# A change to a kernel

A Trainium2 kernel in raw Bass. Each change is traced through the code before it is run; then its result is given, and at the end why.

## The inputs

From the reference program:

~~~python
D_MODEL = 1024
BATCH = 1
SEQ = 256
DEPTH = 2
N_A_LAYERS = DEPTH // 2
N_B_LAYERS = DEPTH - N_A_LAYERS
EPS = 1e-6
NEG_INF = -1e30
GDN_QK_HEADS = 8
GDN_V_HEADS = 16
GDN_HEAD_DIM = 128
GDN_QK_DIM = GDN_QK_HEADS * GDN_HEAD_DIM
GDN_V_DIM = GDN_V_HEADS * GDN_HEAD_DIM
GDN_CONV_DIM = 2 * GDN_QK_DIM + GDN_V_DIM
GDN_IN_DIM = GDN_CONV_DIM + GDN_V_DIM + 2 * GDN_V_HEADS
GDN_CONV_WIDTH = 4
GDN_CHUNK = 64
SWA_Q_HEADS = 16
SWA_KV_HEADS = 4
SWA_GROUP = SWA_Q_HEADS // SWA_KV_HEADS
SWA_HEAD_DIM = 64
SWA_WINDOW = 128
SWA_BLOCK = 128
REL_BUCKETS = 32
REL_MAX_DISTANCE = 128
D_FF = 2816
FFN_CONV_WIDTH = 3
DEPTH_2 = 1
CHUNK = 64
Q_BLOCK = 128
GLA_HEADS = 4
GLA_DK = 128
GLA_DV = 256
GLA_LOWRANK = 16
GLA_GATE_TEMP = 16.0
MLA_HEADS = 8
MLA_Q_LORA = 384
MLA_KV_LORA = 256
MLA_NOPE = 128
MLA_ROPE = 64
MLA_V = 128
ROPE_THETA = 10000.0
D_FF_2 = ((8 * D_MODEL // 3 + 255) // 256) * 256
NORM_EPS = 1e-6
D_IN = sum(IN_SPLITS)
GLA_WIDTH = GLA_HEADS * GLA_DV
def setup_inputs(seed=0):
    out = dict(first_inputs(seed))
    for name, value in second_inputs(seed + 1).items():
        if name != "x":
            out[name + "_2"] = value
    return out
def setup_inputs(seed=0):
    import zlib
    import numpy as np
    out = dict(_drawn_inputs(seed))
    spreads = {}
    factors = {'kv_norm_w': 6.245,
     'b_norm_w': 8.0,
     'b_sinks': 15.092,
     'gla_norm_2': 27.816,
     'q_norm_2': 8.0,
     'kv_norm_2': 8.0,
     'b_gate_2': 8.0,
     'post_mix_norm_2': 3.307,
     'pre_ffn_norm_2': 3.408,
     'post_ffn_norm_2': 49.477,
     'b_a2_2': 3.87}
    for name, (base, spread) in spreads.items():
        noise = np.random.default_rng([zlib.crc32(name.encode()), seed]).standard_normal(out[name].shape)
        drawn = base * np.exp(spread * noise) if base else spread * noise
        out[name] = jnp.asarray(drawn.astype(out[name].dtype))
    for name, factor in factors.items():
        out[name] = (out[name] * factor).astype(out[name].dtype)
    return out
~~~

## The kernel

This version passes the check below. Parts that the changes do not touch are left out, as marked.

~~~python
from contextlib import ExitStack
import numpy as np
import concourse.bass as bass
from concourse import mybir
F32 = mybir.dt.float32
F32R = mybir.dt.float32r
I32 = mybir.dt.int32
ALU = mybir.AluOpType
ACT = mybir.ActivationFunctionType
AX = mybir.AxisListType
P = 128
SEQ, NT = 256, 2
D, KD = 1024, 8
UNIT = 1024
RING = 6
EPS = 1e-6
BIG = 1e30
# ... lines 18 to 20 left out
FF, NF = 2816, 22
AH, AHD = 16, 64
GH, GDV = 4, 256
# ... lines 24 to 34 left out
UNITS = _n
# ... lines 36 to 43 left out
NCOLS = _n
# ... lines 45 to 58 left out
def build(nc, x, stream, cols, tabs, rows, w_a2, rel_table, positions, out, band_scratch):
    with ExitStack() as ctx:
# ... lines 61 to 64 left out
        def sems(stage, names):
            return Named(**{n: sem(f"{stage}_{n}") for n in names.split()})
        raw = sb("raw", [P, RING, UNIT])
        whi = sb("whi", [P, RING, UNIT], F32R)
        wlo = sb("wlo", [P, RING, UNIT], F32R)
        xpair = sb("xpair", [P, 16, 2 * SEQ], F32R)
        xhi, xlo = xpair[:, :, 0:SEQ], xpair[:, :, SEQ:2 * SEQ]
        fhi = sb("fhi", [P, 4, SEQ], F32R)
        flo = sb("flo", [P, 4, SEQ], F32R)
        rbc = sb("rbc", [P, SEQ])
        resid = sb("resid", [P, NT, D])
        scr = sb("scr", [P, NT, D])
        col = sb("col", [P, NCOLS])
# ... lines 78 to 80 left out
        small = sb("small", [P, 48])
        stat = sb("stat", [P, 72])
# ... lines 83 to 93 left out
        ps = [ctx.enter_context(nc.psum_tensor(f"bank{b}", [P, 512], F32)) for b in range(6)]
# ... lines 95 to 102 left out
        ident, ones, tri = tabv("ident"), tabv("ones"), tabv("tri")
        landed = [sem(f"landed{s}") for s in range(RING)]
        hi_ready, lo_ready, unit_done = sem("hi_ready"), sem("lo_ready"), sem("unit_done")
# ... lines 106 to 126 left out
        def three(out_ap, a_hi, a_lo, b_hi, b_lo, start, stop):
            nc.tensor.matmul(out_ap, a_hi, b_hi, start=start, stop=False)
            nc.tensor.matmul(out_ap, a_hi, b_lo, start=False, stop=False)
            return nc.tensor.matmul(out_ap, a_lo, b_hi, start=False, stop=stop)
# ... lines 131 to 136 left out
        def pairs_still(pe, n, bank, on_the_way=None, at=0):
# ... lines 138 to 161 left out
        def tokens_still(pe, n, banks, slots, width, ah, al, first, last, halves_first=False, bank_done=None):
# ... lines 163 to 177 left out
        def half_still(pe, n, h, slot, first, last=False):
# ... lines 179 to 194 left out
        dve_link = chain(nc.vector, "dve_chain")
        act_link = chain(nc.scalar, "act_chain")
        root_tmp = sb("root_tmp", [P, 32])
# ... lines 198 to 204 left out
        def inverse_root_of_one(dve, y, w, n, eps, tmp, done=None):
# ... lines 206 to 211 left out
        TURNS = {"a": [("a_norm", 0)], "ffn0": [("ffn0_norm", 0)], "b": [("kv_norm", 0), ("b_norm", 8)],
# ... lines 213 to 216 left out
        RAW = {"ffn0": 0, "b": 1, "ffn1": 2, "mix": 3, "ffn2": 4}
# ... lines 218 to 226 left out
        def keep_clock(pe, bank, n):
            for _ in range(n // 4):
                pe.matmul(bank[:], ident, tab[:, 0:512], start=True, stop=True)
            for _ in range(n % 4):
                pe.matmul(bank[:, 0:P], ident, ident, start=True, stop=True)
        def split_of(key, copy=0):
            return lambda k: TB[key].split + 8 * copy + k + 1
        def hi_of(act, key, copy, k):
            name, slot = TURNS[key][copy]
# ... lines 236 to 238 left out
            act.activation(xhi[:, slot + k, :], turn_bank(key, k // 2)[:, k % 2 * SEQ:k % 2 * SEQ + SEQ],
                           ACT.Copy, scale=weight_of(name, k)).then_inc(TR.hi, 1)
        def lo_of(dve, key, copy, k):
            name, slot = TURNS[key][copy]
            dve.wait_ge(TR.hi, split_of(key, copy)(k | 1))
            dve.scalar_tensor_tensor(xlo[:, slot + k, :], turn_bank(key, k // 2)[:, k % 2 * SEQ:k % 2 * SEQ + SEQ],
                                     weight_of(name, k), xhi[:, slot + k, :].bitcast(F32), ALU.mult,
                                     ALU.subtract).then_inc(TR.lo, 1)
        NORMS = {k: i for i, k in enumerate(["a", "ffn0", "b", "ffn1", "final", "mix", "post_mix",
                                             "ffn2", "post_ffn"])}
# ... lines 249 to 255 stand in the diff
        def square(act, key, i, src, junk):
            c = 8 * NORMS[key] + i
            act.activation(junk, src, ACT.Square, accum_out=stat[:, c:c + 1]).then_inc(squares, 1)
        def root_dve(dve, key, pad, done=None, first=None):
            b, n = 8 * NORMS[key], NORMS[key]
            y, w, tmp = root_of(key), pad[:, 0:2], pad[:, 2:4]
            dve.wait_ge(squares, 4 * n + 4)
            for t in range(NT):
                ins = dve.tensor_scalar(w[:, t:t + 1], stat[:, b + t:b + t + 1], stat[:, b + 2 + t:b + 3 + t],
                                        -0.5 / D, ALU.add, ALU.mult)
            dve_link(ins)
            if first is not None:
                for t in range(NT):
                    c = root_of(first)[:, t:t + 1]
                    ins = dve.tensor_scalar(w[:, t:t + 1], w[:, t:t + 1], c, c, ALU.mult, ALU.mult)
                dve_link(ins)
            dve_link(dve.tensor_scalar(w, w, -0.5 * EPS, None, ALU.add))
            dve_link(dve.tensor_scalar(y.bitcast(I32), w.bitcast(I32), -0.5,
# ... lines 274 to 283 left out
        def raw_act(act, key, norm, last, junk=scr, beside=None):
# ... lines 285 to 341 left out
        def half_both(pe, n, bank, t, k):
            pe.wait_ge(TR.lo, TB["ffn2"].split + 8 * t + k + 1)
            pe.wait_ge(lo_ready, n.u + 1)
            w, own, last = slice(k * P, k * P + P), slice(t * P, t * P + P), t == 1 and k == KD - 1
# ... lines 346 to 348 left out
        def halves_still(pe, units, outs):
# ... lines 350 to 356 left out
            for k in range(KD):
# ... lines 358 to 360 left out
                for n, o in zip(units, outs):
                    mm = half_both(pe, n, o, 1, k)
                    if k == KD - 1:
                        mm.then_inc(unit_done, 1)
        def half_root_dve(dve, key, t, pad):
            b, y, w, tmp = 8 * NORMS[key], root_of(key)[:, t:t + 1], pad[:, 0:1], pad[:, 1:2]
            dve.wait_ge(squares, 4 * NORMS[key] + 2 * t + 2)
            dve_link(dve.tensor_scalar(w, stat[:, b + t:b + t + 1], stat[:, b + 2 + t:b + 3 + t], -0.5 / D, ALU.add, ALU.mult))
            dve_link(dve.tensor_scalar(w, w, -0.5 * EPS, None, ALU.add))
            dve_link(dve.tensor_scalar(y.bitcast(I32), w.bitcast(I32), -0.5,
                                       float(0x5F3759DF - 0x400000 - 0x40000000), ALU.mult, ALU.add))
            for _ in range(3):
                dve_link(dve.scalar_tensor_tensor(tmp, w, y, y, ALU.mult, ALU.mult))
# ... lines 374 to 379 stand in the diff
                tok = slice(t * P, t * P + P)
                for n, slot in zip(units, slots):
                    pe.wait_ge(lo_ready, n.u + 1)
                    mm = three(ACC[t][h], ah[:, slot, tok], al[:, slot, tok], whi[:, n.s, cols], wlo[:, n.s, cols],
                               False, n is units[1])
                    if i == 3:
# ... lines 386 to 391 stand in the diff
                if k in (2, 3):
                    turn_pair(pe, key, k)
                pe.wait_ge(TR.lo, split_of(key)(k))
                for n, o in zip(units, outs):
                    pe.wait_ge(lo_ready, n.u + 1)
                    w = slice(k * P, k * P + P)
                    if key == "b":
                        mm = three(o, whi[:, n.s, w], wlo[:, n.s, w], xhi[:, k, :], xlo[:, k, :], k == 0, k == KD - 1)
                    else:
                        mm = both(o, whi[:, n.s, w], wlo[:, n.s, w], k, k == 0, k == KD - 1)
                    if k == KD - 1:
                        mm.then_inc(unit_done, 1)
        def bcast_root(pe, key, norm, bank):
            pe.wait_ge(RS.root, RAW[key] + 1)
            for t in range(NT):
                mm = pe.matmul(bank[:, t * P:t * P + P], root_of(norm)[:, t:t + 1].broadcast_to([P, P]), ident,
                               start=True, stop=True)
            mm.then_inc(RS.bcast, 1)
        FS = sems("ffn", "low summed scaled first tap conv silu act hi lo")
# ... lines 411 to 419 left out
        ACC = [[ps[0][:], ps[1][:]], [ps[2][:], ps[3][:]]]
        def ffn_unit(f, j, i, what):
            b = BASE[f"ffn{f}"]
            if what == "down":
                return unit(b + (3 * j + 6 if j < NF - 5 else 2 * NF + j), 2 * i)
            half = 0 if what == "gate" else 1
            return unit(b + half + (2 * j if j < 2 else 3 * j - 2 if j < NF - 2 else 3 * j - 3 if j == NF - 2 else 3 * j - 4), 2 * i)
        FKEY = ("ffn0", "ffn1", "ffn2")
        def ffn_pe(pe, f, conv, next_key=None):
# ... lines 429 to 442 left out
            def down(j, i, first=False):
# ... lines 444 to 446 left out
            first_tile = [ffn_unit(f, 0, 0, what) for what in ("gate", "val")], [ffn_bank(0, 0), ffn_bank(0, 1)]
            if key == "ffn2":
# ... lines 449 to 453 left out
            pe.wait_ge(RS.copied, RAW[key] + 1)
            down(0, 0, first=True)
            with pe.Fori(0, 4) as i:
                for j in (3, 4, 5, 6):
                    up(j, i)
                    down(j - 2, i)
            up(19, 0)
            up(20, 0)
            up(21, 0)
            down(17, 0)
# ... lines 464 to 471 stand in the diff
                act.wait_ge(unit_done, n.u + 1)
                if j >= 1:
                    act.wait_ge(s.summed, 2 * (before + j - 1 + 4 * i) + half + 1)
                act.activation(ffn_low[:, half, :], ffn_bank(j, half)[:, SEQ:2 * SEQ], ACT.Copy).then_inc(s.low, 1)
            def first_tap(j, i, half, dst):
                tile, src = j + 4 * i, ffn_bank(j, half)[:, 0:SEQ]
                act.wait_ge(s.scaled, 2 * (before + tile) + half + 1)
                if j >= 2:
                    act.wait_ge(s.act, before + tile - 1)
                if conv:
                    act.activation(dst[:, j % 2, :], src, ACT.Identity, bias=colv(f"bias{f}", tile + half * NF),
                                   scale=colv(f"conv{f}", 88 + tile + half * NF)).then_inc(s.first, 1)
                else:
                    act.activation(dst[:, j % 2, :], src, ACT.Silu).then_inc(s.silu, 1)
            def high_part(j, i):
                act.wait_ge(s.act, before + j + 4 * i + 1)
                if j >= 4:
                    act.wait_ge(unit_done, ffn_unit(f, j - 4, i, "down").u + 1)
                act.activation(fhi[:, j % 4, :], ffn_product(j), ACT.Copy).then_inc(s.hi, 1)
            def tile_of(j, i):
# ... lines 492 to 499 left out
                if conv:
                    first_tap(j, i, 1, ffn_v)
                    act.wait_ge(s.conv, 2 * (before + j + 4 * i) + 1)
# ... lines 503 to 566 left out
        CV = sems("conv", "root bcast root_copied scaled first conv silu square turned copied_k")
# ... lines 568 to 583 left out
        band = sb("band", [P, 384])
# ... lines 585 to 650 left out
        def qk_pe(pe):
# ... lines 652 to 657 left out
            mm.then_inc(unit_done, 1)
            for b in range(16):
                if b == 3:
                    pe.wait_ge(GT.copied, 1)
                if b >= 4:
                    pe.wait_ge(CV.conv, b - 3)
                if b == 0:
                    n = unit(BASE["qk"])
                    pe.wait_ge(FIRST.lo, 1)
                    for k in range(KD):
# ... lines 668 to 670 left out
                        mm = three(proj_bank(0)[:, 0:SEQ], whi[:, n.s, w], wlo[:, n.s, w], xhi[:, k, :], xlo[:, k, :],
                                   k == 0, k == KD - 1)
                    mm.then_inc(unit_done, 1)
                else:
                    weights_still(pe, unit(BASE["qk"] + b), [proj_bank(b)[:, 0:SEQ]], KD, 0)
                if b == 0:
                    pe.wait_ge(GT.copied, 1)
                    for t in range(NT):
                        mm = pe.transpose(ps[7][:, t * 32:t * 32 + 32], cba[0:32, t * P:t * P + P], ident[0:32, 0:32])
                    mm.then_inc(GT.ba, 1)
                    pe.wait_ge(CV.root, 1)
                    for t in range(NT):
                        mm = pe.matmul(ps[6][:, t * P:t * P + P], root_of("a")[:, t:t + 1].broadcast_to([P, P]), ident,
                                       start=True, stop=True)
                    mm.then_inc(CV.bcast, 1)
                if b == 6:
# ... lines 687 to 693 stand in the diff
                    pe.wait_ge(IN.band, 1)
                    pe.matmul(ps[7][:, 0:32], tri, gsc[:, G * 32:G * 32 + 32], start=True, stop=True)
                    pe.matmul(ps[7][:, 32:64], ones, gsc[:, G * 32:G * 32 + 32], start=True,
                              stop=True).then_inc(GT.cum, 1)
                if b == 3:
                    turn_block(pe, 0)
                if b >= 3:
                    turn_block(pe, b - 2)
        def conv_scaled(dve, b):
            dve.wait_ge(unit_done, (BASE["qk"] + b if b < 16 else BASE["v"] + b - 16) + 1)
            bank = proj_bank(b)[:, 0:SEQ]
            dve.tensor_tensor(bank, bank, rbc[:], ALU.mult).then_inc(CV.scaled, 1)
        def conv_first(act, b):
# ... lines 707 to 711 left out
            act.activation(cy[:, b % 2, :], proj_bank(b)[:, 0:SEQ], ACT.Copy,
                           scale=colv("conv_a", 96 + b)).then_inc(CV.first, 1)
        def conv_taps(dve, b):
# ... lines 715 to 722 left out
            ins.then_inc(CV.conv, 1)
# ... lines 724 to 732 left out
        def sum_squares(act, b):
            act.wait_ge(CV.turned, b + 1)
            for t in range(NT):
# ... lines 736 to 738 left out
                act.activation(csq, turn_bank_of(b)[:, t * P:t * P + P], ACT.Square,
                               accum_out=gsc[:, c:c + 1]).then_inc(CV.square, 1)
# ... lines 741 to 760 left out
        def scratch(bank, i, n=16):
            return bank[:, i * 32:i * 32 + n].rearrange("p (t g) -> p t g", t=NT)
        def key_roots(dve):
            w, tmp, rk = (scratch(ps[7], i) for i in (2, 3, 4))
# ... lines 765 to 774 left out
        def query_roots(dve):
            w, tmp = (scratch(ps[4], i) for i in range(2))
# ... lines 777 to 866 left out
        def z_act(act):
            act.wait_ge(GT.cum_copied, 1)
            def decays(g):
                act.wait_ge(DN.sums, g + 1)
                for i in range(4):
                    ins = act.activation(DA[:, 4 * g + i, :], ps[6 + g % 2][:, i * P:i * P + P], ACT.Exp,
                                         bias=scalar(NGC, i // 2, 2 * g + i % 2))
# ... lines 874 to 897 left out
            def silu_z(c, order=(0, 1)):
                for t in order:
                    act.activation(ZS[:, t, c * 512:c * 512 + 512], z_bank(c, t)[:], ACT.Silu,
                                   scale=root_of("a")[:, t:t + 1]).then_inc(DN.z_silu, 1)
            for u in range(3, 12):
                refill(act, BASE["z"] + u)
                if u == 4:
                    act.wait_ge(DN.w_made, 1)
                    act.activation(TN[0:32, :, 32:64], ones[0:32, 0:32].unsqueeze(1).broadcast_to([32, 32, 32]), ACT.Copy,
                                   scale=0.0).then_inc(DN.cleared, 1)
# ... lines 908 to 919 left out
        def solve_dve(dve):
# ... lines 921 to 944 left out
            for j in range(1, 31):
                n = 31 - j
                tmp = outer[:, 0:n * j].rearrange("p (a b) -> p a b", a=n)
# ... lines 948 to 1122 left out
        def delta_act(act):
            def first_values(g):
                act.wait_ge(DN.vn1p, g + 1)
                for i, dst in ((V1D, VN_STATE), (RK2B, VN_OUT)):
                    for r in range(2):
                        ins = act.activation(dst[:, r * P:r * P + P], ps[4][:, r * P:r * P + P], ACT.Copy,
                                             scale=scalar(i, 0, 2 * g + r))
# ... lines 1130 to 1135 left out
            def query_states(g):
                act.wait_ge(DN.r2, g + 1)
                for r in range(2):
                    ins = act.activation(S1[:, r * P:r * P + P], ps[6][:, SEQ + r * P:SEQ + r * P + P], ACT.Copy,
                                         scale=scalar(EGC, 1, 2 * g + r))
                ins.then_inc(DN.qs, 1)
            def second_values(g):
                act.wait_ge(DN.vn2p, g + 1)
                for r in range(2):
                    ins = act.activation(VN_OUT[:, r * P:r * P + P], ps[4][:, r * P:r * P + P], ACT.Copy,
                                         scale=scalar(RK2B, 1, 2 * g + r))
# ... lines 1147 to 1305 left out
        SW = sems("swa", "bias rows cleared copied copied_v")
# ... lines 1307 to 1392 left out
        def swa_act(act):
# ... lines 1394 to 1402 left out
            def exps(b):
                act.wait_ge(AT.maxed, b + 1)
                for r in range(2):
                    for t, own in enumerate((slice(0, P + 1), slice(P + 1, 386))):
                        ins = act.activation(SP[b % 2][:, r, own], SP[b % 2][:, r, own], ACT.Exp, scale=-1.0,
                                             bias=att(0, AH)[:, 2 * b + r, t:t + 1], accum_out=att(1, AH)[:, 2 * b + r, t:t + 1])
# ... lines 1409 to 1435 left out
        def swa_dve(dve):
# ... lines 1437 to 1446 left out
            def maxima(b):
# ... lines 1448 to 1450 left out
                for r in range(2):
                    for t, own in enumerate((slice(0, P + 1), slice(P + 1, 386))):
                        j = 2 * b + r
                        ins = dve.tensor_tensor_reduce(SP[b % 2][:, r, own], ps[4 + r][:, own],
                                                       bias_[:, j, t:t + (P + 1, SEQ + 1)[t]], 1.0, BIG, ALU.add, ALU.min,
                                                       accum_out=att(0, AH)[:, j, t:t + 1])
# ... lines 1457 to 1480 left out
        MX = sems("mix", "w_a2 row_gate row_post row_ffn copied fed la_made la_x la_ln la suffix decays kdec "
                  "c_squares c_ready c_turned c_hi c_lo gates_in sigmoid kv state o o_squares gated uq_copied up_copied "
                  "keys_turned roped ogla_bank ya_used omla_half mixed")
# ... lines 1484 to 1501 left out
        row_ffn, _t = carve(_t, D)
# ... lines 1503 to 1507 left out
        junk, _t = carve(0, NT, D)
# ... lines 1509 to 1512 left out
        OSQ, CSQ = att_stat[:, 32:48], att_stat[:, 64:72]
# ... lines 1514 to 1701 left out
        def block2_act(act):
# ... lines 1703 to 1729 left out
            for i, (src, width) in enumerate(((CQ, QL), (CKV, KVL))):
                for t in range(NT):
                    act.activation(LX[:, t, 0:width], src[:, t, :], ACT.Square,
                                   accum_out=CSQ[:, 2 * i + t:2 * i + t + 1]).then_inc(MX.c_squares, 1)
# ... lines 1734 to 1738 left out
            def chunk(c):
                name = CHUNKS[c]
                last = BASE[name[:-1]] + int(name[-1]) * 4 + 3
# ... lines 1742 to 1756 left out
            for t, h, cols in BANKS:
                act.activation(resid[:, t, cols], scr[:, t, cols], ACT.Copy,
                               scale=root_of("final")[:, t:t + 1]).then_inc(rescaled, 1)
# ... lines 1760 to 1765 left out
            for n, (bank, name, ks, slot) in enumerate(((4, "q_norm", (0, 1), 8), (5, "q_norm", (2,), 10),
                                                        (6, "kv2_norm", (0, 1), 11))):
                act.wait_ge(MX.c_turned, n + 1)
                for i, k in enumerate(ks):
                    act.activation(xhi[:, slot + i, :], ps[bank][:, i * SEQ:i * SEQ + SEQ], ACT.Copy,
                                   scale=colv(name, k)).then_inc(MX.c_hi, 1)
            chunk(4)
            def squares_of(t):
                act.wait_ge(MX.o, t + 1)
                for h in range(GH):
                    own = slice(h * GDV, h * GDV + GDV)
                    ins = act.activation(OG[:, t, own], ps[4 + h // 2][:, h % 2 * GDV:h % 2 * GDV + GDV], ACT.Square,
                                         accum_out=OSQ[:, t * GH + h:t * GH + h + 1])
# ... lines 1779 to 1843 left out
            def mixed_square(n):
                t, h, cols = HALVES[n]
                if n < 3:
                    act.wait_ge(RS.bank, 3 * RAW["ffn2"] + n + 1)
                else:
                    act.wait_ge(unit_done, BASE["ffn2"])
                b, c = 8 * NORMS["post_mix"], 2 * h + t
                act.activation(junk[:, t, cols], ACC[t][h], ACT.Square, accum_out=stat[:, b + c:b + c + 1]).then_inc(squares, 1)
            def added_square(n):
                t, h, cols = HALVES[n]
                act.wait_ge(RS.added, 4 * RAW["ffn2"] + n + 1)
                b, c = 8 * NORMS["ffn2"], 2 * h + t
                act.activation(scr[:, t, cols], resid[:, t, cols], ACT.Square, accum_out=stat[:, b + c:b + c + 1]).then_inc(squares, 1)
# ... lines 1857 to 1868 left out
            added_square(0)
            added_square(1)
            for k in range(KD):
                half_hi(act, 1, k)
            added_square(2)
            added_square(3)
            for k in (6, 7):
# ... lines 1876 to 1890 stand in the diff
            root_dve(dve, "mix", ps[7], first="final")
            dve.tensor_tensor(root_of("mix"), root_of("mix"), root_of("final"), ALU.mult).then_inc(RS.root, 1)
            dve.wait_ge(RS.copied, RAW["mix"] + 1)
            dve.wait_ge(unit_done, BASE["x"] + 1)
            dve.tensor_tensor(XB, ps[4][:, 0:SEQ], rbc[:], ALU.mult).then_inc(MX.fed, 1)
            for h in range(GH):
                dve.wait_ge(unit_done, BASE["gq"] + h + 1)
                dve.scalar_tensor_tensor(GQT[:, h, :], ps[(5, 6, 0, 1)[h]][:, 0:SEQ], float(P) ** -0.5, rbc[:],
# ... lines 1899 to 1914 left out
            dve.wait_ge(MX.copied, 6)
            dve.tensor_tensor(GK, GK, LX, ALU.mult).then_inc(MX.kdec, 1)
            dve.wait_ge(IN.sin, 2)
# ... lines 1918 to 1957 left out
            def gated(t):
                y, w, tmp = OSQ[:, 8 + t * GH:8 + t * GH + GH], ps[7][:, 0:GH], ps[7][:, GH:2 * GH]
# ... lines 1960 to 2041 left out
            for half in range(2):
# ... lines 2043 to 2051 left out
                for t in range(NT):
                    dve.tensor_tensor(GA[:, t, cols], GA[:, t, cols], ACC[t][half], ALU.add).then_inc(MX.mixed, 1)
# ... lines 2054 to 2056 left out
            def weighted(n):
                t, h, cols = HALVES[n]
                dve.wait_ge(squares, 4 * NORMS["post_mix"] + n + 1)
                dve_link(dve.tensor_tensor(ACC[t][h], ACC[t][h], row_post[:, cols], ALU.mult))
            def add_scaled(n):
                t, h, cols = HALVES[n]
                x = resid[:, t, cols]
                dve.scalar_tensor_tensor(x, ACC[t][h], root_of("post_mix")[:, t:t + 1], x, ALU.mult, ALU.add).then_inc(RS.added, 1)
            weighted(0)
            half_root_dve(dve, "post_mix", 0, ps[4])
            add_scaled(0)
            weighted(1)
# ... lines 2069 to 2071 left out
            weighted(2)
            half_root_dve(dve, "post_mix", 1, ps[0])
            add_scaled(2)
            weighted(3)
            add_scaled(3)
            for k in range(KD):
                half_lo(dve, 1, k)
            root_dve(dve, "ffn2", ps[1], RS.root)
            ffn_dve(dve, 2, False)
            dve.wait_ge(MX.row_ffn, 16)
# ... lines 2082 to 2120 stand in the diff
        posi = area[:, _o:_o + SEQ].bitcast(I32)
        H0, H1 = slice(0, 512), slice(512, D)
        def load_start(sp):
            sp.dma_start(resid[:, 0, :], x[0:P, :]).then_inc(IN.x0, 16)
            sp.dma_start(resid[:, 1, H0], x[P:SEQ, H0]).then_inc(IN.x1, 16)
            sp.dma_start(raw[:, 0, 0:BA], stream[0][:, 0:BA]).then_inc(landed[0], 16)
            sp.dma_start(resid[:, 1, H1], x[P:SEQ, H1]).then_inc(IN.x1_rest, 16)
            load_unit(sp, unit(1))
            sp.dma_start(col[:], cols).then_inc(IN.cols, 16)
            load_unit(sp, unit(2))
            load_unit(sp, unit(3))
            sp.dma_start(tab[:, P:NTABS], tabs[:, P:NTABS]).then_inc(IN.tabs, 16)
            load_unit(sp, unit(4))
            load_unit(sp, unit(5))
        def load_parameters(act):
            act.dma_start(tab[:, 0:P], tabs[:, 0:P]).then_inc(IN.ident, 16)
            act.dma_start(first_col[:], cols[:, COL["a_norm"]:COL["a_norm"] + KD]).then_inc(IN.a_norm, 16)
            act.dma_start(small[:], rows["small"].broadcast_to([P, 48])).then_inc(IN.small, 16)
            act.dma_start(rel[0:32, :], rel_table).then_inc(IN.rel, 16)
        def band_out(act):
            act.wait_ge(IN.band, 1)
            act.dma_start(band_scratch, band[0:16, :].unsqueeze(1).broadcast_to([16, P, 384])).then_inc(IN.band_out, 16)
        def rope_act(act):
            for n, dst in enumerate((sinT, cosT)):
                act.wait_ge(IN.angle, n + 1)
                act.activation(dst[:], dst[:], ACT.Sin).then_inc(IN.sin, 1)
        def start_pe(pe):
            pe.wait_ge(IN.warm, 1)
            for _ in range(WARM):
                pe.matmul(ps[3][:, 0:384], band[:, 0:P], band[:], start=True, stop=True)
            pe.wait_ge(IN.ident, 16)
# ... lines 2152 to 2154 left out
            for k in range(KD):
                if k % 4 == 0:
                    pe.wait_ge((IN.x1, IN.x1_rest)[k // 4], 16)
                pe.transpose(ps[k][:, P:SEQ], resid[:, 1, k * P:k * P + P], ident).then_inc(TR.turned, 1)
        def start_act(act):
            load_parameters(act)
            act.wait_ge(IN.warm, 2)
            act.preload_act_table_set("natural_log_exp_and_others")
            act.wait_ge(landed[0], 16)
            act.activation(whi[:, 0, 0:BA], raw[:, 0, 0:BA], ACT.Copy).then_inc(hi_ready, 1)
            act.wait_ge(IN.a_norm, 16)
            for k in range(KD):
                act.wait_ge(TR.turned, k + 1)
                act.activation(xhi[:, k, :], ps[k][:, 0:SEQ], ACT.Copy, scale=first_col[:, k:k + 1]).then_inc(TR.hi, 1)
            act.wait_ge(landed[1], 16)
            act.activation(whi[:, 1, H0], raw[:, 1, H0], ACT.Copy).then_inc(FIRST.hi, 1)
            act.activation(whi[:, 1, H1], raw[:, 1, H1], ACT.Copy).then_inc(hi_ready, 1)
            round_unit(act, unit(2))
            act.wait_ge(IN.x1, 16)
            square(act, "a", 1, resid[:, 1, H0], scr[:, 1, H0])
            act.wait_ge(IN.x1_rest, 16)
            square(act, "a", 3, resid[:, 1, H1], scr[:, 1, H1])
            round_unit(act, unit(3))
            act.wait_ge(IN.small, 16)
            act.activation(small[:, 16:32], small[:, 16:32], ACT.Exp).then_inc(GT.rates, 1)
            gates_copy(act)
            round_unit(act, unit(4))
            act.wait_ge(CV.bcast, 1)
            act.activation(rbc[:], ps[6][:, 0:SEQ], ACT.Copy).then_inc(CV.root_copied, 1)
# ... lines 2184 to 2191 stand in the diff
            for n, cols_ in ((0, H0), (2, H1)):
                dve.tensor_tensor_reduce(scr[:, 0, cols_], resid[:, 0, cols_], resid[:, 0, cols_], 1.0, 0.0, ALU.mult, ALU.add,
                                         accum_out=stat[:, n:n + 1]).then_inc(squares, 1)
            dve.wait_ge(IN.a_norm, 16)
            for k in range(KD):
                dve.wait_ge(TR.hi, k + 1)
                dve.scalar_tensor_tensor(xlo[:, k, :], ps[k][:, 0:SEQ], first_col[:, k:k + 1], xhi[:, k, :].bitcast(F32),
                                         ALU.mult, ALU.subtract).then_inc(TR.lo, 1)
            dve.wait_ge(FIRST.hi, 1)
            dve.tensor_tensor(wlo[:, 1, H0], raw[:, 1, H0], whi[:, 1, H0].bitcast(F32), ALU.subtract).then_inc(FIRST.lo, 1)
            dve.wait_ge(TR.lo, 6)
            root_dve(dve, "a", ps[5], CV.root)
# ... lines 2204 to 2206 left out
            dve.tensor_tensor(col[:, c:c + 8], col[:, c:c + 8], col[:, COL["final_col"]:COL["final_col"] + 8],
                              ALU.mult)
        def rope_angles(dve):
# ... lines 2210 to 2213 left out
            dve.wait_ge(IN.pos, 16)
            dve_link(dve.tensor_copy(ang, posi))
            dve_link(dve.tensor_scalar(ang, ang, colv("inv_freq"), None, ALU.mult))
            for dst, quarter in ((sinT, 0.0), (cosT, 0.25)):
                dve_link(dve.tensor_scalar(first, ang, float(0.5 / np.pi), quarter, ALU.mult, ALU.add))
# ... lines 2219 to 2223 left out
                dve.tensor_scalar(dst[:], rest, -limit, None, ALU.max).then_inc(IN.angle, 1)
                dve.wait_ge(IN.angle, 1 if quarter == 0.0 else 2)
        out_done = sem("out_done")
        block = ctx.enter_context(nc.Block())
        @block.sync
        def _(sp):
            load_start(sp)
            with sp.Fori(1, UNITS // RING) as i:
                for k in range(RING):
# ... lines 2233 to 2243 stand in the diff
        def _(pool):
            ahead = BASE["cq"] + RING - 2
            own = ahead // RING
            pool.wait_ge(lo_ready, 1)
            pool.wait_ge(hi_ready, 2)
            pool.wait_ge(FIRST.lo, 1)
            pool.tensor_tensor(wlo[:, 1, H1], raw[:, 1, H1], whi[:, 1, H1].bitcast(F32), ALU.subtract).then_inc(lo_ready, 1)
# ... lines 2251 to 2258 left out
            for n, (t, h, cols) in enumerate(BANKS):
                pool.wait_ge(RS.added, 4 * RAW["mix"] + n + 1)
                pool.tensor_tensor(scr[:, t, cols], resid[:, t, cols], row_final[:, cols], ALU.mult).then_inc(RS.weighted, 1)
            for k in range(ahead, (own + 1) * RING):
                rest_of_unit(pool, unit(k))
            with pool.Fori(own + 1, UNITS // RING) as i:
                for k in range(RING):
# ... lines 2266 to 2274 stand in the diff
            qk_act(act)
            band_out(act)
            z_act(act)
            delta_act(act)
            raw_act(act, "ffn0", "ffn0", BASE["ffn0"] - 1)
            copy_root(act, "ffn0", ps[1][:, 0:SEQ])
            ffn_act(act, 0, True, lambda tile: swa_load(act, tile))
# ... lines 2282 to 2319 left out
def t5_buckets(dist):
    n = np.maximum(dist, 0)
    nf = np.maximum(n, 1).astype(np.float32)
    scale = np.float32(np.log(128 / 16))
# ... lines 2324 to 2352 left out
def lay_out(a):
# ... lines 2354 to 2365 left out
    up, down = f["ffn_w_up"], f["ffn_w_down"]
# ... lines 2367 to 2402 left out
    cols = np.concatenate([c[name].astype(np.float32) for name, _ in COLS], 1)
# ... lines 2404 to 2424 left out
~~~

## The check

Each version is built for the chip and then run in the instruction-level simulator with its race detector on. The run must end, and the outputs must be finite and agree with the reference within bounds. A version can fail by a data race, a semaphore race, a deadlock, NaN or inf, wrong values, a read of memory that it has not written, or a refusal by the build. The simulator fills memory that was never written with NaN and refuses most reads of bytes that still belong to an earlier tile.

## Change 1, to the kernel above

~~~diff
--- before.py
+++ after.py
@@ -249,7 +249,8 @@
         squares, rescaled = sem("squares"), sem("rescaled")
         HALVES = [(t, h, slice(h * 512, h * 512 + 512)) for t in range(NT) for h in range(2)]
         BANKS = [(t, h, slice(h * 512, h * 512 + 512)) for h in range(2) for t in range(NT)]
-        RS = sems("resid", "bank added weighted root bcast copied shrunk finished")
+        RS = sems("resid", "bank added weighted root bcast copied lifted finished")
+        END = sems("end", "sqrt")
         def root_of(key):
             b = 8 * NORMS[key]
             return stat[:, b + 4:b + 6]
@@ -374,6 +375,8 @@
                 dve_link(dve.scalar_tensor_tensor(y, tmp, 1.5, y, ALU.add, ALU.mult))
         def last_two_still(pe, units, slots, ah, al, order=BANKS, next_key=None):
             for i, (t, h, cols) in enumerate(order):
+                if i == 3 and not next_key:
+                    break
                 if i == 3 and next_key:
                     turn_pair(pe, next_key, 0)
                     turn_pair(pe, next_key, 1)
@@ -386,6 +389,13 @@
                         mm.then_inc(unit_done, 1)
                 if i < 3:
                     mm.then_inc(RS.bank, 1)
+        def last_bank_by_quarters(pe, units, slots, ah, al):
+            for c in range(2):
+                cols = slice(512 + 256 * c, 768 + 256 * c)
+                for n, slot in zip(units, slots):
+                    mm = three(ACC[1][1][:, 256 * c:256 * c + 256], ah[:, slot, P:SEQ], al[:, slot, P:SEQ], whi[:, n.s, cols],
+                               wlo[:, n.s, cols], False, c == 1 and n is units[1])
+                mm.then_inc(RS.bank, 1)
         def two_still(pe, key, units, outs):
             pe.wait_ge(RS.added, 4 * RAW[key] + 3)
             for k in range(KD):
@@ -464,8 +474,10 @@
             down(18, 0)
             down(19, 0)
             pe.wait_ge(s.lo, before + NF)
-            last_two_still(pe, [ffn_unit(f, j, 0, "down") for j in (NF - 2, NF - 1)], [(NF - 2) % 4, (NF - 1) % 4], fhi, flo,
-                           BANKS if conv else HALVES, next_key)
+            last = [ffn_unit(f, j, 0, "down") for j in (NF - 2, NF - 1)], [(NF - 2) % 4, (NF - 1) % 4], fhi, flo
+            last_two_still(pe, *last, BANKS if conv else HALVES, next_key)
+            if key == "ffn2":
+                last_bank_by_quarters(pe, *last)
         def ffn_act(act, f, conv, beside=None):
             s, before = FS, NF * f
             def low_part(j, i, half, n):
@@ -687,7 +699,7 @@
                     pe.wait_ge(GT.g, 1)
                     pe.wait_ge(IN.tabs, 16)
                     pe.wait_ge(IN.rel, 16)
-                    pe.wait_ge(IN.rel_row, 1)
+                    pe.wait_ge(IN.warm, 3)
                     pe.matmul(ps[7][0:16, 128:128 + BANDX], rel[0:33, :], tabv("buckets")[0:33, 0:BANDX], start=True,
                               stop=True).then_inc(IN.band_ps, 1)
                 if b == 8:
@@ -1876,15 +1888,46 @@
                 refill(act, BASE["w2"] + k)
             copy_root(act, "ffn2", ps[1][:, 0:SEQ])
             ffn_act(act, 2, False)
-            for n, (t, h, cols) in enumerate(HALVES):
-                if n < 3:
-                    act.wait_ge(RS.bank, 3 * RAW["ffn2"] + 4 + n)
-                else:
-                    act.wait_ge(unit_done, UNITS)
+            act.preload_act_table_set("sqrt_and_others")
+            b = 8 * NORMS["post_ffn"]
+            mean = root_tmp[:, 24:27]
+            def bank_square(n):
+                t, h, cols = HALVES[n]
+                act.wait_ge(RS.bank, 3 * RAW["ffn2"] + 4 + n)
                 square(act, "post_ffn", n, ACC[t][h], junk[:, t, cols])
+            def lift(h):
+                act.activation(scr[:, 0, h * 512:h * 512 + 512], ACC[0][h], ACT.Copy).then_inc(RS.lifted, 1)
+            def mean_part(i, n, bias):
+                act.wait_ge(squares, 4 * NORMS["post_ffn"] + n + 1)
+                act_link(act.activation(mean[:, i:i + 1], stat[:, b + n:b + n + 1], ACT.Identity, bias=bias, scale=1.0 / D))
+            def quarter_square(c):
+                act.wait_ge(RS.bank, 3 * RAW["ffn2"] + 7 + c)
+                n = b + (3, 6)[c]
+                act.activation(junk[:, 1, 512 + 256 * c:768 + 256 * c], ACC[1][1][:, 256 * c:256 * c + 256], ACT.Square,
+                               accum_out=stat[:, n:n + 1]).then_inc(squares, 1)
+            def square_root(t, n, i):
+                act.wait_ge(squares, 4 * NORMS["post_ffn"] + (2, 5)[t])
+                act.activation(ps[5 + t][:, 0:1], stat[:, b + n:b + n + 1], ACT.Sqrt, bias=mean[:, i:i + 1],
+                               scale=1.0 / D).then_inc(END.sqrt, 1)
+            bank_square(0)
+            lift(0)
+            mean_part(0, 0, root_tmp[:, 31:32])
+            bank_square(1)
+            square_root(0, 1, 0)
+            lift(1)
+            bank_square(2)
+            mean_part(1, 2, root_tmp[:, 31:32])
+            quarter_square(0)
+            mean_part(2, 3, mean[:, 1:2])
+            quarter_square(1)
+            square_root(1, 6, 2)
             act.wait_ge(RS.root, RAW["ffn2"] + 2)
-            for t, h, cols in HALVES[:2]:
-                act.activation(scr[:, t, cols], ACC[t][h], ACT.Copy, scale=root_of("post_ffn")[:, t:t + 1]).then_inc(RS.shrunk, 1)
+            for h in range(2):
+                cols = slice(h * 512, h * 512 + 512)
+                act.wait_ge(RS.weighted, 4 + h + 1)
+                act.activation(scr[:, 0, cols], scr[:, 0, cols], ACT.Copy, scale=root_of("post_ffn")[:, 0:1]).then_inc(RS.lifted, 1)
+            act.wait_ge(rescaled, 6)
+            act.dma_start(out[P:SEQ, 512:D], resid[:, 1, 512:D]).then_inc(out_done, 16)
         def block2_dve(dve):
             raw_dve(dve, "mix", BASE["cq"] - 1)
             root_dve(dve, "final", ps[7])
@@ -2082,39 +2125,40 @@
             base = 8 * NORMS["post_ffn"]
             def in_place(n):
                 t, h, cols = HALVES[n]
-                dve.wait_ge(squares, 4 * NORMS["post_ffn"] + n + 1)
-                dve_link(dve.tensor_tensor(ACC[t][h], ACC[t][h], row_ffn[:, cols], ALU.mult))
-            def first_half(t):
-                dve.wait_ge(squares, 4 * NORMS["post_ffn"] + 2 * t + 1)
-                dve_link(dve.tensor_scalar(ps[4][:, t:t + 1], stat[:, base + 2 * t:base + 2 * t + 1], -0.5 / D, -0.5 * EPS,
-                                           ALU.mult, ALU.add))
+                return dve.tensor_tensor(ACC[t][h], ACC[t][h], row_ffn[:, cols], ALU.mult)
+            def mean_in(t, n, col):
+                w = ps[4][:, t:t + 1]
+                dve.wait_ge(squares, 4 * NORMS["post_ffn"] + n)
+                c = stat[:, base + col:base + col + 1]
+                if col in (0, 2):
+                    dve_link(dve.tensor_scalar(w, c, -0.5 / D, -0.5 * EPS, ALU.mult, ALU.add))
+                else:
+                    dve_link(dve.scalar_tensor_tensor(w, c, -0.5 / D, w, ALU.mult, ALU.add))
             def root_of_rows(t):
-                y, w, tmp = stat[:, base + 4 + t:base + 5 + t], ps[4][:, t:t + 1], ps[4][:, 2 + t:3 + t]
-                dve.wait_ge(squares, 4 * NORMS["post_ffn"] + 2 * t + 2)
-                dve_link(dve.scalar_tensor_tensor(w, stat[:, base + 2 * t + 1:base + 2 * t + 2], -0.5 / D, w, ALU.mult, ALU.add))
-                dve_link(dve.tensor_scalar(y.bitcast(I32), w.bitcast(I32), -0.5,
-                                           float(0x5F3759DF - 0x400000 - 0x40000000), ALU.mult, ALU.add))
-                for i in range(3):
+                y, w, tmp = root_of("post_ffn")[:, t:t + 1], ps[4][:, t:t + 1], ps[4][:, 2 + t:3 + t]
+                dve.wait_ge(END.sqrt, t + 1)
+                dve_link(dve.reciprocal(y, ps[5 + t][:, 0:1]))
+                for i in range(2):
                     dve_link(dve.scalar_tensor_tensor(tmp, w, y, y, ALU.mult, ALU.mult))
                     ins = dve.scalar_tensor_tensor(y, tmp, 1.5, y, ALU.add, ALU.mult)
-                    if t or i < 2:
+                    if i == 0:
                         dve_link(ins)
-                    else:
-                        ins.then_inc(RS.root, 1)
-            first_half(0)
-            in_place(0)
-            in_place(1)
+                ins.then_inc(RS.root, 1)
+            mean_in(0, 1, 0)
+            mean_in(0, 2, 1)
             root_of_rows(0)
-            first_half(1)
-            in_place(2)
+            mean_in(1, 3, 2)
+            dve_link(in_place(2))
+            mean_in(1, 4, 3)
+            mean_in(1, 5, 6)
             root_of_rows(1)
-            for n in (2, 3):
-                t, h, cols = HALVES[n]
-                if n == 3:
-                    in_place(3)
-                dve.scalar_tensor_tensor(resid[:, t, cols], ACC[t][h], root_of("post_ffn")[:, t:t + 1], resid[:, t, cols],
+            dve_link(in_place(3))
+            dve.wait_ge(RS.root, RAW["ffn2"] + 3)
+            for h in range(2):
+                cols = slice(h * 512, h * 512 + 512)
+                dve.scalar_tensor_tensor(resid[:, 1, cols], ACC[1][h], root_of("post_ffn")[:, 1:2], resid[:, 1, cols],
                                          ALU.mult, ALU.add).then_inc(rescaled, 1)
-        IN = sems("in", "tabs ident a_norm cols small pos rel x0 x1 x1_rest band_ps band band_out sin warm rel_row angle")
+        IN = sems("in", "tabs ident a_norm cols small pos rel x0 x1 x1_rest band_ps band band_out sin warm angle")
         rel = sb("rel", [P, 16])
         first_col = sb("first_col", [P, KD])
         turns, _o = carve(12800, SEQ)
@@ -2184,8 +2228,9 @@
             gates_act(act)
         def start_dve(dve):
             dve.memset(band[:], 0.0).then_inc(IN.warm, 1)
-            dve.memset(root_tmp[:], 0.0).then_inc(IN.warm, 1)
-            dve.memset(rel[32:33, :], -BIG).then_inc(IN.rel_row, 1)
+            dve.memset(root_tmp[:, 31:32], EPS)
+            dve.memset(root_tmp[:, 0:31], 0.0).then_inc(IN.warm, 1)
+            dve.memset(rel[32:33, :], -BIG).then_inc(IN.warm, 1)
             dve.wait_ge(hi_ready, 1)
             dve.tensor_tensor(wlo[:, 0, 0:BA], raw[:, 0, 0:BA], whi[:, 0, 0:BA].bitcast(F32), ALU.subtract).then_inc(lo_ready, 1)
             dve.wait_ge(IN.x0, 16)
@@ -2233,11 +2278,11 @@
                     load_unit(sp, unit(k, i))
             for k in range(UNITS // RING * RING, UNITS):
                 load_unit(sp, unit(k))
-            for n, (t, h, cols) in enumerate(HALVES):
-                if t == 0:
-                    sp.wait_ge(RS.finished, n + 1)
+            for n, (t, h, cols) in enumerate((HALVES[0], HALVES[2], HALVES[1])):
+                if t:
+                    sp.wait_ge(rescaled, 5)
                 else:
-                    sp.wait_ge(rescaled, 4 + n - 1)
+                    sp.wait_ge(RS.finished, h + 1)
                 sp.dma_start(out[t * P:t * P + P, cols], resid[:, t, cols]).then_inc(out_done, 16)
             sp.wait_ge(out_done, 16 * len(HALVES))
         @block.gpsimd
@@ -2266,9 +2311,15 @@
                     rest_of_unit(pool, unit(k, i))
             for k in range(UNITS // RING * RING, UNITS):
                 rest_of_unit(pool, unit(k))
-            for n, (t, h, cols) in enumerate(HALVES[:2]):
-                pool.wait_ge(RS.shrunk, n + 1)
-                pool.tensor_tensor(resid[:, t, cols], resid[:, t, cols], scr[:, t, cols], ALU.add).then_inc(RS.finished, 1)
+            pool.wait_ge(MX.row_ffn, 16)
+            for h in range(2):
+                cols = slice(h * 512, h * 512 + 512)
+                pool.wait_ge(RS.lifted, h + 1)
+                pool.tensor_tensor(scr[:, 0, cols], scr[:, 0, cols], row_ffn[:, cols], ALU.mult).then_inc(RS.weighted, 1)
+            for h in range(2):
+                cols = slice(h * 512, h * 512 + 512)
+                pool.wait_ge(RS.lifted, 2 + h + 1)
+                pool.tensor_tensor(resid[:, 0, cols], resid[:, 0, cols], scr[:, 0, cols], ALU.add).then_inc(RS.finished, 1)
         @block.scalar
         def _(act):
             start_act(act)
~~~

### Trace

1. The hunks, in order.
- `RS`: `shrunk` becomes `lifted`; a new semaphore `END.sqrt`.
- `last_two_still`: breaks at i == 3 when `next_key` is absent.
- `last_bank_by_quarters`: PE writes `ACC[1][1]`, which is `ps[3]`, as columns 0:256 and then 256:512, with one `RS.bank` increment each.
- `ffn_pe`: calls it for "ffn2".
- `qk_pe`: waits `IN.warm` >= 3 instead of `IN.rel_row`.
- `block2_act`: table preload; `mean` in `root_tmp[:, 24:27]`; squares into stat columns b+0 to b+3 and b+6; lifts of banks 0 and 1 to `scr[:, 0]`; square roots to `ps[5]` and `ps[6]`; a DMA of the last output half.
- `block2_dve`: means in `ps[4]`, reciprocal, two Newton steps, `in_place` for banks 2 and 3 only.
- `IN` loses `rel_row`; `start_dve` sets `root_tmp[:, 31:32]` to EPS.
- SP stores three output halves.
- Pool multiplies `scr[:, 0]` by `row_ffn` and adds it to `resid[:, 0]`.

2. `RS.bank` counts. `RAW["ffn2"]` is 4. `mixed_square` waits 13, 14, 15, so the ffn2 down product raises it to 16, 17, 18 for i = 0, 1, 2. `bank_square(n)` waits 12 + 4 + n = 16, 17, 18. The quarters raise it to 19 and 20, and `quarter_square(c)` waits 12 + 7 + c = 19, 20. The counts match.

3. Does the break lose work? For ffn2, `order` is HALVES, so i = 3 is (1, 1), exactly the bank that the new helper computes. `cols = slice(512 + 256 * c, 768 + 256 * c)` gives weight columns 512:768 and 768:1024, matching PSUM columns 0:256 and 256:512. Both units were already waited for with `lo_ready` at i = 0. The lost `unit_done` increments had `act.wait_ge(unit_done, UNITS)` as their printed user, which is removed too. Whether another caller omits `next_key` stands in lines left out.

4. The square columns. NORMS gives post_ffn 8, so b = 64 and the base of `squares` is 32. `stat` has 72 columns; b+6 = 70 is inside it, and the roots occupy 68 and 69. Increments run 33 (bank 0), 34 (bank 1), 35 (bank 2), 36 (first quarter), 37 (second quarter). `mean_part` waits 33, 35, 36; `square_root` waits 34 and 37. DVE's `mean_in` waits 33, 34, 35, 36, 37 for columns 0, 1, 2, 3, 6. Every column is read after its own increment.

5. The values. For t = 1, mean[1] = S2/D + EPS, mean[2] = S3/D + mean[1], and Sqrt takes S6/D + mean[2]: the full mean plus EPS. The reciprocal is then the root. `w` is -0.5(mean + EPS), and `(w*y*y + 1.5)*y` is the Newton step. Row 0 works the same way. `root_tmp[:, 31:32]` is set by DVE before the memset that raises `IN.warm` to 2, which ACT waits for in `start_act`. VectorE is a strict FIFO by the Trainium skill's "PSUM — Partial Sum Buffer". Whether an omitted line rewrites column 31 cannot be read.

6. `IN.warm` gets three increments, all from DVE: 1 for `band`, 2 for `root_tmp`, 3 for `rel[32:33]`. PE's first wait is 1, ACT's is 2, and `qk_pe` waits 3, so the bias row is written before its read. The ladder closes.

7. The ACT/Pool ladder. Pool raised `RS.weighted` to 4 in the mix stage. ACT's lifts raise `RS.lifted` to 1 and 2; Pool waits for those and raises `weighted` to 5 and 6. ACT waits `4 + h + 1` = 5, 6, scales `scr` and raises `lifted` to 3 and 4; Pool waits `2 + h + 1` = 3, 4 before its add. ACT's wait for `RS.root` 6 is met by `root_of_rows(0)`, which needs `END.sqrt` 1, issued earlier on ACT. DVE's wait for 7 is met by its own preceding instruction. No cycle appears. Pool touches SBUF only.

8. The stores. `rescaled` stands at 4 after "final"; DVE brings it to 5 and 6. SP waits `finished` 1, `rescaled` 5, `finished` 2; ACT waits `rescaled` 6 and stores the fourth half. `out_done` gets four times 16, equal to the awaited 64.

9. PSUM banks on the DVE side. Do DVE and ACT meet on banks 0 to 3? Banks 0 and 1 are now read by ACT alone. `in_place(2)` follows the wait for 35, after ACT's last printed access to bank 2. `in_place(3)` follows `mean_in(1, 5, 6)`, which waits 37, after both quarter squares. DVE uses `ps[4]`; `ps[5]` and `ps[6]` pass from ACT to DVE by `END.sqrt`. These close.

10. PSUM bank 3 between PE and ACT. After `three` for both units at c = 0, PE performs `mm.then_inc(RS.bank, 1)`, making 19. Its next instructions are six matmuls into `ACC[1][1][:, 256:512]`, with no wait before them. ACT executes `act.wait_ge(RS.bank, 3 * RAW["ffn2"] + 7 + c)` with c = 0, satisfied at 19, and reads `ACC[1][1][:, 0:256]` on all 128 partitions. Both slices lie in `ps[3]`, declared `[P, 512]` F32, one 2 KiB bank. Does disjointness of columns help?

11. The Trainium skill, "PSUM — Partial Sum Buffer", says it does not: two engines in the same bank and quadrant collide even at disjoint columns, a TensorE write against a ScalarE read included, and ordering must go by bank and quadrant. All four quadrants are shared here. PE does not wait for `squares` 36 before the second quarter, and ACT's wait for 20 comes only after the first quarter square. So neither access precedes the other through any semaphore.

12. Does other work on ACT push the read past PE's last matmul? `bank_square(2)` and `mean_part(1, 2, ...)` stand before it, but they are released by 18 and 35, not by PE's completion of 20. That can move the time of the read without ordering it. The surrounding code separates such accesses: `lo_of` waits `split_of(key, copy)(k | 1)`, so both ACT reads of a two-turn bank finish before DVE reads either half. The new quarter pair lacks such a wait.

13. Weighing. Counts, columns, arithmetic, stores and the Pool ladder agree. The standing fault is the unordered pair on `ps[3]`: PE's write of 256:512 against ACT's square of 0:256, built into the quarter scheme on every schedule. A detector that judged only byte overlap would let it through, but the check names a PSUM bank conflict as a race. The unseen callers without `next_key` and column 31 are lesser doubts. The forecast is a data race on bank 3.

Verdict before the run: it fails with a data race (chance of passing: 22 in 100).

### Result

The version failed with a data race.

~~~text
PsumBankConflict: PSUM bank conflict (core 0): Activation READ(bank3) and the earlier PE WRITE(bank3) both use PSUM bank 3, partitions 0-31, and nothing orders them: the earlier instruction is PE instruction #6490 and engine Activation is only synchronized with PE instructions through #6484.
Prior Instruction I-9544 :  PE Matmult out=[dt.float32@bank3_set+256:[[512, 128], [1, 256]]] in=[dt.float32r@whi_set+3840:[[6144, 128], [1, 256]], dt.float32r@flo_set+384:[[1024, 128], [1, 128]]] start_tensor_calc=False stop_tensor_calc=True tile_size=(128, 128) tile_position=(0, 0)  update:S[resid_bank]++1
Current Instruction I-3358 : ACT Activation wait:S[resid_bank]>=19 out=[dt.float32@area_set+1536:[[19900, 128], [1, 256]], dt.float32@stat_set+67:[[72, 128], [1, 1]]] in=[dt.float32@bank3_set:[[512, 128], [1, 256]], 0, 1, 0] func=ActivationFunctionType.Square  update:S[squares]++1
~~~

## Trying a fix

Step 10 found this fault: the waiting square reads columns 0:256 of bank 3 at `RS.bank` 19, PE #6484, while the reported write, at `bank3_set+256`, is #6490, the sixth matmul later, which raises 20. The square must wait for 20.

~~~diff
--- before.py
+++ after.py
@@ -1902,5 +1902,5 @@
                 act_link(act.activation(mean[:, i:i + 1], stat[:, b + n:b + n + 1], ACT.Identity, bias=bias, scale=1.0 / D))
             def quarter_square(c):
-                act.wait_ge(RS.bank, 3 * RAW["ffn2"] + 7 + c)
+                act.wait_ge(RS.bank, 3 * RAW["ffn2"] + 8)
                 n = b + (3, 6)[c]
                 act.activation(junk[:, 1, 512 + 256 * c:768 + 256 * c], ACC[1][1][:, 256 * c:256 * c + 256], ACT.Square,
~~~

Both quarter squares now wait for 20, raised by PE's last matmul into bank 3, so the bank passes whole from PE to ACT. PE waits for nothing that ACT supplies there, so no cycle arises. The two square increments stay 36 and 37, and DVE still takes bank 3 after 37. The remaining risk is a later fault that the first one hid, perhaps in `root_tmp` column 31 or the stores. Chance of passing: 86 in 100.

The patched version passed the check.

The pass confirms the diagnosis in the simulator; the patched version was not run on a chip. The patch cures the fault: both quarter squares follow PE's last write to the bank. It gives up the overlap of the first quarter's square with PE's second quarter, which is not allowed while both use all four quadrants of one bank. A PE wait for `squares` 36 before the c = 1 pass was not tried. The try's doubts about column 31 and the stores did not show as faults.

## Why change 1 failed

The deciding rule is on the Trainium skill's page "PSUM — Partial Sum Buffer": two engines must be ordered by bank and quadrant, and disjoint columns do not help. Before the change, ACT squared the last bank only after `act.wait_ge(unit_done, UNITS)`, which PE's last matmul into it satisfied.

A chip would be harmed whenever the accesses overlap in time. The same page gives `PSUM_COLLISION`, status 1004 and wrong read data for such pairs.

The trace in hindsight. The forecast was right. Steps 10 and 11 decided it, by the order of the increments and the bank rule, and step 12 rightly refused to count earlier ACT work as order. One clause had no printed ground: step 13 says that the check names a PSUM bank conflict as a race, but the printed check lists a data race and does not mention PSUM banks. The result settles step 13's doubt about a detector that judged only byte overlap: this one goes by bank. Step 3's callers without `next_key` and step 5's column 31 rested on left-out lines. The patched version keeps both the break and the bias in column 31, so its pass in the simulator gives no sign of a fault in either.

To carry over. When a change splits one PSUM bank's result into column pieces so that a reader can start early, check that a wait orders the read against every write of the other engine into that bank and quadrant, not only against the piece being read. One cure, as in the patched version: the reader waits for the later pieces too.
